# A change to a kernel

A Trainium2 kernel in raw Bass. Each change is traced through the code before it is run; then its result is given, and at the end why.

## The inputs

From the reference program:

~~~python
D_MODEL = 1024
BATCH = 1
SEQ = 512
DEPTH = 1
A_HEADS = 8
A_KV_HEADS = 2
A_HEAD_DIM = 64
WINDOW = 128
BLOCK = 128
N_BUCKETS = 32
MAX_DISTANCE = 128
B_HEADS = 4
B_KEY_DIM = 64
B_VAL_DIM = 128
B_RANK = 16
GATE_TAU = 16.0
CHUNK = 64
N_GROUPS = 4
EXPERTS_PER_GROUP = 8
TOP_K = 2
D_EXPERT = 256
EPS = 1e-6
NEG_INF = -1e30
IN_SPLITS = (
    A_HEADS * A_HEAD_DIM,
    A_KV_HEADS * A_HEAD_DIM,
    A_KV_HEADS * A_HEAD_DIM,
    B_HEADS * B_KEY_DIM,
    B_HEADS * B_KEY_DIM,
    B_HEADS * B_VAL_DIM,
    B_HEADS * B_VAL_DIM,
    B_RANK,
    D_MODEL,
    D_MODEL,
)
IN_WIDTH = sum(IN_SPLITS)
kernel_name = "hybrid_swa_gla_hier_moe_encoder"
_drawn_inputs = setup_inputs
def setup_inputs(seed: int = 0) -> dict:
    key = jax.random.key(seed)
    ks = jax.random.split(key, 22)
    f32 = jnp.float32
    def nrm(k, shape, scale):
        return jax.random.normal(k, shape, f32) * scale
    bk = B_HEADS * B_KEY_DIM
    return {
        "x": nrm(ks[0], (BATCH, SEQ, D_MODEL), 1.0),
        "w_in": nrm(ks[1], (DEPTH, D_MODEL, IN_WIDTH), D_MODEL ** -0.5),
        "rel_bias": nrm(ks[2], (N_BUCKETS, A_HEADS), 0.5),
        "attn_sink": nrm(ks[3], (DEPTH, A_HEADS), 0.5),
        "gla_wr_fwd": nrm(ks[4], (DEPTH, B_RANK, bk), B_RANK ** -0.5),
        "gla_br_fwd": nrm(ks[5], (DEPTH, bk), 0.1),
        "gla_wr_bwd": nrm(ks[6], (DEPTH, B_RANK, bk), B_RANK ** -0.5),
        "gla_br_bwd": nrm(ks[7], (DEPTH, bk), 0.1),
        "gla_norm": 1.0 + nrm(ks[8], (DEPTH, B_VAL_DIM), 0.01),
        "w_branch_a": nrm(ks[9], (DEPTH, A_HEADS * A_HEAD_DIM, D_MODEL), (A_HEADS * A_HEAD_DIM) ** -0.5),
        "w_branch_b": nrm(ks[10], (DEPTH, B_HEADS * B_VAL_DIM, D_MODEL), (B_HEADS * B_VAL_DIM) ** -0.5),
        "w_out": nrm(ks[11], (DEPTH, D_MODEL, D_MODEL), D_MODEL ** -0.5),
        "norm_mix": 1.0 + nrm(ks[12], (DEPTH, D_MODEL), 0.01),
        "norm_ffn": 1.0 + nrm(ks[13], (DEPTH, D_MODEL), 0.01),
        "router_group_w": nrm(ks[14], (DEPTH, D_MODEL, N_GROUPS), D_MODEL ** -0.5),
        "router_group_b": nrm(ks[15], (DEPTH, N_GROUPS), 0.01),
        "router_expert_w": nrm(ks[16], (DEPTH, D_MODEL, N_GROUPS * EXPERTS_PER_GROUP), D_MODEL ** -0.5),
        "router_expert_b": nrm(ks[17], (DEPTH, N_GROUPS * EXPERTS_PER_GROUP), 0.01),
        "expert_w_gate": nrm(ks[18], (DEPTH, N_GROUPS, EXPERTS_PER_GROUP, D_MODEL, D_EXPERT), D_MODEL ** -0.5),
        "expert_w_up": nrm(ks[19], (DEPTH, N_GROUPS, EXPERTS_PER_GROUP, D_MODEL, D_EXPERT), D_MODEL ** -0.5),
        "expert_w_down": nrm(ks[20], (DEPTH, N_GROUPS, EXPERTS_PER_GROUP, D_EXPERT, D_MODEL), D_EXPERT ** -0.5),
        "norm_final": 1.0 + nrm(ks[21], (D_MODEL,), 0.01),
    }
def setup_inputs(seed=0):
    import zlib
    import numpy as np
    out = dict(_drawn_inputs(seed))
    spreads = {}
    factors = {'attn_sink': 28.272,
     'gla_br_bwd': 2.861,
     'gla_norm': 17.917,
     'router_group_b': 44.267,
     'router_expert_b': 14.642,
     'norm_final': 30.056,
     'rel_bias': 2.855,
     'norm_ffn': 4.923}
    for name, (base, spread) in spreads.items():
        noise = np.random.default_rng([zlib.crc32(name.encode()), seed]).standard_normal(out[name].shape)
        drawn = base * np.exp(spread * noise) if base else spread * noise
        out[name] = __import__('jax').numpy.asarray(drawn.astype(out[name].dtype))
    for name, factor in factors.items():
        out[name] = (out[name] * factor).astype(out[name].dtype)
    return out
~~~

## The kernel

This version passes the check below. Parts that the changes do not touch are left out, as marked.

~~~python
import math
from contextlib import ExitStack
import numpy as np
import concourse.bass as bass
from concourse import mybir
F32 = mybir.dt.float32
F32R = mybir.dt.float32r
BF16 = mybir.dt.bfloat16
I32 = mybir.dt.int32
U32 = mybir.dt.uint32
ALU = mybir.AluOpType
ACT = mybir.ActivationFunctionType
AX = mybir.AxisListType.X
P = 128
SEQ = 512
D = 1024
NT = SEQ // P
KC = D // P
# ... lines 19 to 23 left out
GH, GK, GV, RANK = 4, 64, 128, 16
HALF = P // 2
TAU = 16.0
NG, NE = 4, 8
EXPERTS = NG * NE
FE = 256
# ... lines 30 to 36 left out
R_AT = BG_AT + GH * GV
NGRP = 4
GW = TOKW // NGRP
GATE_A, GATE_B = TOK0 + TOKW, TOK0 + TOKW + D
SLOTS = 64
PAIRS = EXPERTS // 2
LAST = PAIRS - 2
ROUNDS = SEQ // SLOTS
NOWHERE = 2 * SEQ * 2
_at = 0
CONST = {}
# ... lines 48 to 50 left out
    CONST[_name] = (_at, _at + _w)
# ... lines 52 to 89 left out
def hybrid_encoder(nc, x, w_in, rel_bias, attn_sink, wr_f, br_f, wr_b, br_b, gla_norm, w_a, w_b, w_out,
# ... lines 91 to 95 left out
    ctx = ExitStack()
    with ctx:
        def sb(name, shape, dt=F32):
            return ctx.enter_context(nc.sbuf_tensor(name, shape, dt))
        def sem(name):
            return ctx.enter_context(nc.semaphore(name))
        def place_at(at, name, width, dt=F32):
            with ExitStack() as gap:
# ... lines 104 to 116 stand in the diff
        row_norms = sb("row_norms", [P, 6, NT])
        ss, rstd, ss2, rstd2, ss3, rstd3 = (row_norms[:, i_, :] for i_ in range(6))
        softmax = sb("softmax", [P, 4, 2])
# ... lines 120 to 123 left out
        half = sb("half", [P, GH])
        lg = sb("lg", [P, NT, NG + EXPERTS])
        rs = sb("rs", [P, 8, NT])
# ... lines 127 to 132 stand in the diff
        wts = sb("wts", [P, 2, NT])
        ztab, gtab = sb("ztab", [P, P], I32), sb("gtab", [P, P], I32)
        zcol, gcolm = sb("zcol", [P, 3], I32), sb("gcolm", [P, 3], I32)
        cnt = sb("cnt", [1, EXPERTS + PAIRS])
        acti = sb("acti", [1, 116], I32)
        actf = sb("actf", [1, 116])
        WSLOT = 2 * (3 * D * FE) // P
        PART = WSLOT // 6
        XH, XL = 0, KC * 512
        YA = XL + KC * 512
# ... lines 143 to 167 left out
        JOBW = KC * GW
# ... lines 169 to 211 left out
        mgh, mgl = (v3(place_at(a_, n_, KC * 512, F32R), 512) for a_, n_ in ((XH, "merged_high"), (XL, "merged_low")))
        hn_st = v3(place_at(XL, "hn_st", NT * D), D)
# ... lines 214 to 219 stand in the diff
        sel = place_at(SMALL + NT * EXPERTS, "sel", 2 * NT * EXPERTS)[:, :].rearrange("p (k t e) -> p k t e", k=2, t=NT)
# ... lines 221 to 227 stand in the diff
        BOTH = HALF + NG + EXPERTS
        LT_BANK = {0: 0, 2: 2, 3: 4}
        both_halves = place_at(YA + 2 * WSLOT + D + SEQ, "both_halves", NG + EXPERTS)
# ... lines 231 to 244 left out
        for n_ in range(PAIRS):
# ... lines 246 to 263 left out
        zt = place_at(YA + WSLOT, "zt", NT * 2 * D)[:, :].rearrange("p (t w n) -> p t w n", t=NT, w=2)
        gfin = place_at(YA + WSLOT + NT * 2 * D, "gfin", D)[:, :]
        junk3 = place_at(YA + WSLOT + NT * 2 * D + D, "squares3", D)
        ylast = [[place_at(MG + (2 * i_ + j_) * D, f"ylast{i_}{j_}", D, F32R)[:, :] for j_ in range(2)] for i_ in range(2)]
        spare = YA + WSLOT + NT * 2 * D + 2 * D
# ... lines 269 to 279 stand in the diff
            mean_done ssA_done rstd_done xn_done xT_done xh_done xl_done q_hi q_lo k_hi k_lo tokp_done tok_out
            lg_done mx_done nmx_done exp_done norm_done pt_done ptT_out pv_done ya_hi ya_out
# ... lines 282 to 288 stand in the diff
            ly_hi ly_lo comb_done f_acc dve_step act_step pool_step""".split()
        s = {n: sem(n) for n in names}
# ... lines 291 to 302 left out
        def job_view(w, J):
            n = {"q": 256, "k": P, "tok": GW}[jobs[J][0]]
            at = (J % 2) * JOBW
# ... lines 306 to 355 left out
        FB, TB, SCB = (5, 6), (4, 0), (7, 1)
# ... lines 357 to 363 stand in the diff
                 ("scores", 1), ("turn", 2), ("cum", 3), ("F", 8), ("scores", 2), ("turn", 3), ("upd", 0), ("F", 9),
# ... lines 365 to 526 left out
        def _(pool):
# ... lines 528 to 563 left out
            def gather(t, n, k, prev, to=None):
                if prev:
                    pool.wait_ge(s["xt_done"], 2 * n)
                nc.gpsimd.tensor_copy(gcolm[:, k:k + 1], gtab[:, bass.ds(t, 1)]).then_inc(s["gcolm_done"], 1)
                pool.wait_ge(s["gcolm_done"], n)
                pool.sem_inc(s["pool_step"], 1)
                pool.indirect_dma_start(out=xg[k] if to is None else to, out_offset=None, in_=hn_dram,
                                        in_offset=bass.IndirectOffsetOnAxis(ap=gcolm[:, k:k + 1], axis=0),
                                        bounds_check=SEQ - 1, oob_is_err=False).then_inc(s[f"gathered{k}"], 16)
            def scatter(t, n, k):
                pool.wait_ge(s["y_outA"], n + 2)
                nc.gpsimd.tensor_copy(zcol[:, k:k + 1], ztab[:, bass.ds(t, 1)]).then_inc(s["zcol_done"], 1)
                pool.wait_ge(s["y_outD"], n + 2)
                pool.sem_inc(s["pool_step"], 1)
                pool.wait_ge(s["zcol_done"], n + 1)
                pool.sem_inc(s["pool_step"], 1)
                pool.indirect_dma_start(out=z_dram, out_offset=bass.IndirectOffsetOnAxis(ap=zcol[:, k:k + 1], axis=0),
                                        in_=y_sb, in_offset=None,
# ... lines 582 to 594 stand in the diff
                else:
# ... lines 596 to 600 left out
            for k in range(2):
# ... lines 602 to 607 stand in the diff
                    with pool.Fori(0, PAIRS) as j:
                        act_ = pool.value_load(acti[0:1, bass.ds(PAIRS * r + j, 1)], min_val=0, max_val=1)
                        with pool.If(act_ > 0):
                            dv = pool.snap(done, min_val=0, max_val=P)
                            n = LAST + dv
                            pool.wait_ge(s["xt_done"], 2 * n)
                            pool.sem_inc(s["pool_step"], 1)
                            gather(PAIRS + PAIRS * r + j, n + 2, 2, False)
                            scatter(PAIRS + PAIRS * r + j, n, 1)
                            pool.wait_ge(s["scattered1"], 16 * dv + 16 * (LAST // 2 + 1))
                            pool.sem_inc(s["pool_step"], 1)
                            pool.reg_add(done, done, 1)
            pool.sem_inc(s["moe_done"], 1)
# ... lines 621 to 627 left out
        def _(pe):
            mm = nc.tensor.matmul
            def tr(out_, in_):
                n = in_.shape[0]
                return nc.tensor.transpose(out_, in_, K["ident"][0:n, 0:n])
# ... lines 633 to 867 left out
            def keep_busy(n):
                for _ in range(n):
                    mm(bank[0][:, :], onesb[:, :], cst[:, IDENT:IDENT + 256].bitcast(BF16), start=True, stop=True, skip_group_check=True)
# ... lines 871 to 891 left out
                project(k, KC - 1).then_inc(s["wo_done"], 1)
# ... lines 893 to 899 stand in the diff
                pe.wait_ge(s["hnT_outA"], t1)
                pe.wait_ge(s["hnT_outD"], t1)
                ts = slice(t0 * P, t1 * P)
                for c in range(KC):
                    at = (c % 2) * HALF
                    ins = mm(bank[LT_BANK[t0]][at:at + NG + EXPERTS, ts], rw[:, c, :], hnT[:, c, ts],
                             start=(c < 2), stop=(c >= KC - 2), skip_group_check=True)
                ins.then_inc(s["rl_done"], 1)
            def token_major(t0, t1, n):
                pe.wait_ge(s["lt_out"], n)
                if n == 1:
                    pe.wait_ge(s["cb_done"], 5)
# ... lines 912 to 914 left out
                ins.then_inc(s["rl_done"], 1)
# ... lines 916 to 921 left out
            route(3, 4)
# ... lines 923 to 960 stand in the diff
                xv = xg[k].rearrange("p (q c) -> p c q", c=KC)
# ... lines 962 to 1009 left out
                down(n, *weights_of(n))
# ... lines 1011 to 1016 stand in the diff
                    with pe.Fori(0, PAIRS) as j:
                        act_ = pe.value_load(acti[0:1, bass.ds(PAIRS * r + j, 1)], min_val=0, max_val=1)
                        with pe.If(act_ > 0):
                            dv = pe.snap(done, min_val=0, max_val=P)
# ... lines 1021 to 1052 left out
            def last_down(i):
# ... lines 1054 to 1057 left out
                for f in range(2):
                    for j in range(2):
                        for e in range(2):
# ... lines 1061 to 1075 stand in the diff
            last_gate_up(0, 0)
            last_gate_up(0, 1)
            last_turn(1)
# ... lines 1079 to 1109 stand in the diff
            steps = [0]
            def step(ins):
                ins.then_inc(s["act_step"], 1)
                steps[0] += 1
                return steps[0]
            act.dma_start(g8, norm_mix.rearrange("(c p) -> c p", p=P)).then_inc(s["norm_in"], 16)
            for t in range(NT):
                act.wait_ge(s[f"rows_in{t}"], 16)
                A(junk[:, :], x_in[:, t, :], ACT.Square, accum_out=ss[:, t:t + 1]).then_inc(s["ssA_done"], 1)
                act.wait_ge(s["ssA_done"], t + 1)
                if t == 0:
                    act.wait_ge(s["gc_done"], 1)
                    A(gcol[:], bank[KC - 1][:, 0:KC], ACT.Copy).then_inc(s["gcol_done"], 1)
            def split_high(k):
                J = k // 2
# ... lines 1125 to 1129 left out
                for raw, h, _ in half_pieces(k):
                    ins_ = A(h, raw, ACT.Copy)
# ... lines 1132 to 1304 left out
            for u in range(NF + 2, len(units)):
                split_high2(u)
# ... lines 1307 to 1316 stand in the diff
                A(turned_lg[0:BOTH, t0 * P:t1 * P], bank[LT_BANK[t0]][0:BOTH, t0 * P:t1 * P], ACT.Copy).then_inc(s["lt_out"], 1)
            for t in range(3):
# ... lines 1319 to 1327 left out
            act.wait_ge(s["rexp_in"], 1)
            A(group_exp, group_exp, ACT.Exp).then_inc(s["rexp_done"], 1)
            act.wait_ge(s["rexp_in"], 2)
            A(rs[:, 6, :], rs[:, 6, :], ACT.Exp).then_inc(s["rexp_done"], 1)
            def x_evac(n):
                act.wait_ge(s["xt_done"], 2 * n + 1)
                A(xgT[:, 0:4, :], bank[0][:, :].rearrange("p (c n) -> p c n", c=4), ACT.Copy).then_inc(s["xgt_outA"], 1)
# ... lines 1335 to 1337 left out
            def y_evac(n, k, waits, weight):
# ... lines 1339 to 1341 left out
                A(y_sb[:, 0:512], bank[4][:, :], ACT.Copy, scale=weight).then_inc(s["y_outA"], 1)
            def act_body(n, k, waits, following=True):
                silu(n)
                if following:
                    x_evac(n + 1)
# ... lines 1347 to 1353 stand in the diff
                act_body(n, (n + 1) % 2, (n + 1) // 2 if n >= 1 else None, following=(n < LAST - 1))
            act.wait_ge(s["act_done"], 1)
            again = act.value_load(acti[0:1, (ROUNDS - 1) * PAIRS:(ROUNDS - 1) * PAIRS + 1], min_val=0, max_val=1)
            with act.If(again > 0):
                done = act.alloc_register("act_pairs_done")
                act.reg_mov(done, 0)
                with act.Fori(0, ROUNDS - 1) as r:
                    with act.Fori(0, PAIRS) as j:
                        act_ = act.value_load(acti[0:1, bass.ds(PAIRS * r + j, 1)], min_val=0, max_val=1)
                        with act.If(act_ > 0):
                            dv = act.snap(done, min_val=0, max_val=P)
# ... lines 1365 to 1371 stand in the diff
                act.wait_ge(s["lx_done"], 2 * i + 1)
                A(xgT[:, 0:4, :], bank[0][:, :].rearrange("p (c n) -> p c n", c=4), ACT.Copy).then_inc(s["lx_out"], 1)
# ... lines 1374 to 1384 left out
            last_high(0)
# ... lines 1386 to 1395 stand in the diff
            V = nc.vector
            steps = [0]
            def step(ins):
                ins.then_inc(s["dve_step"], 1)
                steps[0] += 1
                return steps[0]
            def link(ins):
                dve.wait_ge(s["dve_step"], step(ins))
            def bc(ap, n):
                return ap.unsqueeze(len(ap.shape)).to_broadcast(list(ap.shape) + [n])
            def scaled(t):
                dve.wait_ge(s["rstd_done"], t + 1)
                V.tensor_scalar(x_in[:, t, :], x_in[:, t, :], rstd[:, t:t + 1], None, ALU.mult).then_inc(s["xn_done"], 1)
            for t in range(NT):
                scaled(t)
            def split_low(k):
                dve.wait_ge(s["hi_done"], k + 1)
                for raw, h, l in half_pieces(k):
                    ins_ = V.tensor_tensor(l, raw, h.bitcast(F32), ALU.subtract)
# ... lines 1415 to 1451 left out
            V.tensor_copy(beforeb[:], K["before"]).then_inc(s["cb_done"], 1)
# ... lines 1453 to 1582 left out
                V.tensor_tensor(both_halves[:, :], K["ident"][:, 0:NG + EXPERTS], K["ident"][:, HALF:BOTH], ALU.add
                                ).then_inc(s["cb_done"], 1)
# ... lines 1585 to 1646 left out
            def residual(t):
                if t == 0:
                    dve.wait_ge(s["res_in"], 16 * NT)
                for n in range(2):
# ... lines 1651 to 1666 stand in the diff
                V.tensor_tensor(lg[:, t0:t1, :], bank[1 + t0][:, t0 * (NG + EXPERTS):t1 * (NG + EXPERTS)].rearrange(
                    "p (t n) -> p t n", n=NG + EXPERTS), rb[:].unsqueeze(1).to_broadcast([P, t1 - t0, NG + EXPERTS]), ALU.add
                    ).then_inc(s["rl_out"], 1)
# ... lines 1670 to 1714 left out
            V.tensor_tensor(shifted, g_lg, bc(gmax, NG), ALU.subtract).then_inc(s["rexp_in"], 1)
# ... lines 1716 to 1730 left out
            V.tensor_reduce(ex, gap, AX, ALU.add).then_inc(s["rexp_in"], 1)
            after(e_)
            link(V.tensor_tensor(one2, one2, bc(ekey, NE), ALU.is_equal))
            link(V.tensor_tensor(one2, one2, bc(g_hot, NE), ALU.mult))
            V.tensor_tensor(selb[:], sel[:, 0], sel[:, 1], ALU.add).then_inc(s["selb_done"], 1)
# ... lines 1736 to 1742 stand in the diff
            V.tensor_scalar(pi[:, 2, :], number, 3, SLOTS, ALU.logical_shift_right, ALU.bitwise_and)
            V.tensor_scalar(pi[:, 4, :], number, 10, PAIRS - 1, ALU.logical_shift_right, ALU.bitwise_and)
            V.tensor_scalar(pi[:, 1, :], number, SLOTS - 1, None, ALU.bitwise_and)
            link(V.tensor_scalar(pi[:, 3, :], number, 2, (ROUNDS - 1) * PAIRS, ALU.logical_shift_right, ALU.bitwise_and))
            u_ = step(V.tensor_tensor(pi[:, 1, :], pi[:, 1, :], pi[:, 2, :], ALU.bitwise_or))
            l_ = step(V.tensor_tensor(pf[:, 1, :], pi[:, 3, :], pi[:, 4, :], ALU.add))
# ... lines 1749 to 1776 stand in the diff
            def hidden(n):
                dve.wait_ge(s["silu2_done"], n + 1)
                V.tensor_tensor(h_sb, h_silu, bank[2][:, FE:2 * FE], ALU.mult).then_inc(s["h_done"], 1)
            def h_evac(n):
                dve.wait_ge(s["ht_done"], n + 1)
                V.tensor_copy(hT, bank[3][:, 0:2 * P].rearrange("p (j n) -> p j n", j=2)).then_inc(s["hTs_done"], 1)
            def y_evac(n, k, waits, weight):
# ... lines 1784 to 1786 left out
                V.tensor_scalar(y_sb[:, 512:1024], bank[5][:, :], weight, None, ALU.mult).then_inc(s["y_outD"], 1)
            def dve_body(n, k, waits, following=True):
                hidden(n)
                if following:
                    x_evac(n + 1)
# ... lines 1792 to 1798 stand in the diff
            x_evac(0)
            dve.wait_ge(s["rexp_done"], 1)
            link(V.tensor_reduce(gsum, shifted, AX, ALU.add))
            dve.wait_ge(s["rexp_done"], 2)
            link(V.tensor_scalar(w1, ex, 1.0, None, ALU.add))
# ... lines 1804 to 1814 stand in the diff
            link(V.tensor_tensor(actf[:, 0:nr].rearrange("p (r j) -> p r j", j=PAIRS),
                                 cnt[:, EXPERTS:].unsqueeze(1).to_broadcast([1, ROUNDS - 1, PAIRS]),
                                 K["thr"][0:1, :].rearrange("p (r j) -> p r j", j=PAIRS), ALU.is_gt))
            link(V.tensor_reduce(actf[:, nr:nr + 1], actf[:, 0:nr], AX, ALU.max))
            V.tensor_copy(acti[:, 0:nr + 1], actf[:, 0:nr + 1]).then_inc(s["act_done"], 1)
            for n in range(LAST):
# ... lines 1821 to 1826 stand in the diff
                    with dve.Fori(0, PAIRS) as j:
                        act_ = dve.value_load(acti[0:1, bass.ds(PAIRS * r + j, 1)], min_val=0, max_val=1)
                        with dve.If(act_ > 0):
                            dv = dve.snap(done, min_val=0, max_val=P)
# ... lines 1831 to 1837 stand in the diff
                            dve.reg_add(done, done, 1)
# ... lines 1839 to 1843 left out
                    V.tensor_scalar(owner[:, i, tt * P:(tt + 1) * P], K["iota"], rel4[:, i, tt:tt + 1], None, ALU.is_equal
                                    ).then_inc(s["ltab_done"], 1)
            def last_hidden(i):
                dve.wait_ge(s["lsilu_done"], i + 1)
                V.tensor_tensor(h_sb, h_silu, bank[2][:, FE:2 * FE], ALU.mult).then_inc(s["lh_done"], 1)
# ... lines 1849 to 1851 left out
            def last_low(i, f):
                dve.wait_ge(s["ly_hi"], 2 * i + f + 1)
                cols = slice(f * 512, (f + 1) * 512)
                V.scalar_tensor_tensor(out=ylast[i][1][:, cols], in0=bank[4 + f][:, :], scalar=wtab[:, LAST + i:LAST + i + 1],
                                       in1=ylast[i][0][:, cols].bitcast(F32), op0=ALU.mult, op1=ALU.subtract).then_inc(s["ly_lo"], 1)
            def accumulate(n, t, f, at):
                cols = slice(f * 512, (f + 1) * 512)
                dve.wait_ge(s["comb_done"], n)
                V.tensor_tensor(x2[:, t, cols], x2[:, t, cols], bank[at][:, :], ALU.add).then_inc(s["f_acc"], 1)
# ... lines 1861 to 1866 left out
            V.tensor_reduce(two_rows, K["ident"].rearrange("p (c w) -> p c w", w=2), AX, ALU.add).then_inc(s["ltab_done"], 1)
            last_hidden(0)
            last_x(1)
# ... lines 1870 to 1889 stand in the diff
            last_low(1, 1)
            dve.wait_ge(s["dve_step"], first_rows)
            final_acc(0)
            dve.wait_ge(s["dve_step"], final_add(1))
# ... lines 1894 to 1902 stand in the diff
        "router_expert_w", "router_expert_b", "expert_w_gate", "expert_w_up", "expert_w_down", "norm_final"]
# ... lines 1904 to 1922 left out
~~~

## The check

Each version is built for the chip and then run in the instruction-level simulator with its race detector on. The run must end, and the outputs must be finite and agree with the reference within bounds. A version can fail by a data race, a semaphore race, a deadlock, NaN or inf, wrong values, a read of memory that it has not written, or a refusal by the build. The simulator fills memory that was never written with NaN and refuses most reads of bytes that still belong to an earlier tile.

## Change 1, to the kernel above

~~~diff
--- before.py
+++ after.py
@@ -104,13 +104,10 @@
                 if at:
                     gap.enter_context(nc.sbuf_tensor(f"below_{name}", [P, at], F32))
                 return gap.enter_context(nc.sbuf_tensor(name, [P, width], dt))
-        tokens_at = place_at(0, "tokens_at", 2 * NT * P, F32R)[:, :].rearrange("p (k n) -> p k n", k=2 * NT)
-        weights_at = place_at(0, "weights_at", 2 * NT * P)[:, :].rearrange("p (k n) -> p k n", k=2 * NT)
         rw = sb("rw", [P, KC, NG + EXPERTS])
         gn = sb("gn", [P, GV])
         cst = sb("cst", [P, CONST_W])
         K = {n: cst[:, a:b] for n, (a, b) in CONST.items()}
-        assert KC * (NG + EXPERTS) + GV + CONST["ident"][0] >= 2 * NT * P
         rb = sb("rb", [P, NG + EXPERTS])
         sink = sb("sink", [P, HEADS])
         gcol = sb("gcol", [P, KC])
@@ -127,6 +124,7 @@
         selb = sb("selb", [P, NT, EXPERTS], BF16)
         beforeb, onesb = sb("beforeb", [P, P], BF16), sb("onesb", [P, P], BF16)
         place = sb("place", [P, 2 * NT])
+        by_pair = sb("by_pair", [P, 2 * NT, PAIRS], F32R)[:, :, :]
         pi = sb("pi", [P, 5, 2 * NT], I32)
         UNIT = float(2 ** 23)
         pf = sb("pf", [P, 2, 2 * NT])
@@ -214,6 +212,7 @@
         gffn = place_at(YA + 2 * WSLOT, "gffn", D)[:, :]
         x2 = v3(place_at(YB, "x2", NT * D), D)
         hnT = v3(place_at(0, "hnT", KC * 512), 512)
+        TURNED = ((0, 1), (2, 3), (4, 5), (3, 5))
         hot = place_at(D, "hot", 2 * NT * P, F32R)[:, :].rearrange("p (k n) -> p k n", k=2 * NT)
         SMALL = XL
         ra = place_at(SMALL, "ra", NT * EXPERTS)[:, :].rearrange("p (t e) -> p t e", t=NT)
@@ -221,7 +220,7 @@
         r4 = place_at(SMALL + 3 * NT * EXPERTS, "r4", 6 * NT * NE)[:, :].rearrange("p (k t i) -> p k t i", k=6, t=NT)
         group_exp = place_at(SMALL + 960, "group_exp", NT * NG)[:, :].rearrange("p (t i) -> p t i", t=NT)
         assert 3 * NT * EXPERTS + 6 * NT * NE <= 768
-        first_in = place_at(SMALL + 768, "first_tokens_in", 4 * NT, F32R)[:, :].rearrange("p (k i) -> p k i", i=2)
+        by_weight = lg[:].rearrange("p t n -> p (t n)")[:, 0:2 * NT * PAIRS].rearrange("p (k j) -> p k j", k=2 * NT)
         pair_base = actf[:, 0:EXPERTS // 2].bitcast(BF16)
         unit_base = actf[:, EXPERTS // 2:EXPERTS // 2 + 1].bitcast(BF16)
         turned_lg = place_at(YA + 2 * WSLOT + D, "turned_logits", SEQ)
@@ -269,11 +268,21 @@
         owner = v3(place_at(spare, "owner", 2 * SEQ, F32R), SEQ)
         two_rows = place_at(spare + 2 * SEQ, "two_rows", P // 2)[:, :]
         assert spare + 2 * SEQ + P // 2 <= YA + 2 * WSLOT
+        hot2 = place_at(spare, "hot2", 2 * NT * P, F32R)[:, :].rearrange("p (k n) -> p k n", k=2 * NT)
+        tokens_at, weights_at = (place_at(spare + 2 * NT * P, n_, 2 * NT * P, dt_)[:, :].rearrange("p (k n) -> p k n", k=2 * NT)
+                                 for n_, dt_ in (("tokens_at", F32R), ("weights_at", F32)))
+        dealt2 = place_at(YA + WSLOT + NT * 2 * D, "dealt_slots2", P)[:, :]
+        assert spare + 4 * NT * P <= YA + 2 * WSLOT
+        TABLE, WEIGHTS = slice(256, 384), slice(384, 512)
         wtab = place_at(SMALL + 768 + 4 * NT, "slot_weights", P)[:, :]
         dealt = place_at(SMALL + 768 + 4 * NT, "dealt_slots", P)[:, :]
         lastw = place_at(SMALL + 768 + 4 * NT + P, "last_tokens", 3 + 2 * NT)
         tokf, rel4, wcol = lastw[:, 0:2], v3(lastw[:, 2:2 + 2 * NT], NT), lastw[:, 2 + 2 * NT:3 + 2 * NT]
-        bank = [ctx.enter_context(nc.psum_tensor(f"bank{i}", [P, 512], F32)) for i in range(8)]
+        bank = [ctx.enter_context(nc.psum_tensor(f"bank{i}", [P, 512], F32)) for i in range(6)]
+        last_rows = ctx.enter_context(nc.psum_tensor("last_rows", [P, D], F32))
+        bank += [last_rows[:, 0:512], last_rows[:, 512:D]]
+        def rows_of(t):
+            return x2[:, t, :] if t < NT - 1 else last_rows[:, :]
         names = """ident_in const_in norm_in onehot_in small_in rows_in0 rows_in1 rows_in2 rows_in3 v_out toep_in res_in gain_in
             raw1_in0 raw1_in1 hi_done lo_done w_used mh_done ml_done
             v_done vrow_done gc_done gcol_done
@@ -282,7 +291,7 @@
             rt_done lr_hi lr_lo z_done abs_done ln_done la_done dk_done dec_done cum_done ecum_done kd_done
             gt_done gt_out kt_out sc_done sc_out s_zero u_done u_out st_done o_done o_sq silu_done yt_in yt_done yb_hi yb_out
             gate_done br_done sig_done mul_done merged out_used wo_done x2_done hn_done hn_out
-            hT_done hnT_outA hnT_outD rl_done lt_out rl_out rexp_in rexp_done selb_done cb_done rank_done hot_done first_done tab_done cnt_done tabs_done act_done
+            hT_done hnT_outA hnT_outD rl_done lt_out rl_out rexp_in rexp_done selb_done cb_done rank_done hot_done first_done cnt_done tabs_done act_done
             xg_zero zcol_done gathered0 gathered1 gathered2 xt_done xgt_outA xgt_outD gate_in0 gate_in1 gate_in2 gate_in3 up_in0 up_in1 up_in2 up_in3 down_in0 down_in1 down_in2 down_in3 g_done u2_done silu2_done h_done ht_done hTs_done dn_done
             y_outA y_outD scattered0 scattered1 gcolm_done moe_done f_add f_last out_done
             lx_done lx_out lu_last lsilu_done lh_done lht_done lhT_done ldn_done ltab_done ws_done ws_out
@@ -357,7 +366,6 @@
         ZB = (2, 3, 7, 1)
         EARLY = {31: (0, 0), 32: (0, 1), 34: (1, 0), 35: (1, 1)}
         EARLY_END = {32: 0, 35: 1}
-        ACC = ((6, 7, 0, 1), (2, 3, 4, 5))
         PLAN = ([("z", 0), ("z", 1), ("half", 2), ("z", 2), ("z", 3), ("F", 2), ("F", 3), ("F", 4),
                  ("dk", 0), ("dk", 1), ("cum", 0), ("half", 5), ("dk", 2), ("dk", 3), ("F", 5),
                  ("turn", 0), ("cum", 1), ("F", 6), ("scores", 0), ("turn", 1), ("cum", 2), ("F", 7),
@@ -582,13 +590,12 @@
                                         bounds_check=2 * SEQ - 1, oob_is_err=False).then_inc(s[f"scattered{k}"], 16)
             def first_gather(k):
                 pool.indirect_dma_start(out=xg[k], out_offset=None, in_=hn_dram,
-                                        in_offset=bass.IndirectOffsetOnAxis(ap=gcolm[:, k:k + 1], axis=0),
+                                        in_offset=bass.IndirectOffsetOnAxis(ap=gtab[:, k:k + 1], axis=0),
                                         bounds_check=SEQ - 1, oob_is_err=False).then_inc(s[f"gathered{k}"], 16)
             pool.wait_ge(s["gcolm_done"], 1)
             first_gather(0)
             pool.wait_ge(s["xt_done"], 2)
             first_gather(1)
-            pool.wait_ge(s["tabs_done"], 1)
             for n in range(LAST):
                 if n + 2 < PAIRS - 1:
                     gather(n + 2, n + 2, n % 2, True)
@@ -602,6 +609,8 @@
                 pool.wait_ge(s[f"scattered{k}"], 16 * (LAST // 2))
             again = pool.value_load(acti[0:1, (ROUNDS - 1) * PAIRS:(ROUNDS - 1) * PAIRS + 1], min_val=0, max_val=1)
             with pool.If(again > 0):
+                pool.wait_ge(s["tabs_done"], 1)
+                pool.sem_inc(s["pool_step"], 1)
                 done = pool.alloc_register("pool_pairs_done")
                 pool.reg_mov(done, 0)
                 with pool.Fori(0, ROUNDS - 1) as r:
@@ -893,7 +902,9 @@
             def turn_hn(t):
                 pe.wait_ge(s["hn_done"], t + 1)
                 for c in range(KC):
-                    ins = tr(bank[2 * t + c // 4][:, (c % 4) * P:(c % 4 + 1) * P], hn_st[:, t, c * P:(c + 1) * P])
+                    if t == NT - 1 and c % 4 == 0:
+                        pe.wait_ge(s["hnT_outD"], 2 + c // 4)
+                    ins = tr(bank[TURNED[t][c // 4]][:, (c % 4) * P:(c % 4 + 1) * P], hn_st[:, t, c * P:(c + 1) * P])
                     if c % 4 == 3:
                         ins.then_inc(s["hT_done"], 1)
             def route(t0, t1):
@@ -923,38 +934,45 @@
             token_major(2, 3, 2)
             token_major(3, 4, 3)
             pe.wait_ge(s["cb_done"], 5)
-            mm(bank[7][:, 0:NT * EXPERTS], onesb[0:1, :], pair_base.unsqueeze(1).to_broadcast([1, NT, EXPERTS]),
+            mm(bank[5][:, 0:NT * EXPERTS], onesb[0:1, :], pair_base.unsqueeze(1).to_broadcast([1, NT, EXPERTS]),
                start=True, stop=False, skip_group_check=True)
-            mm(bank[7][:, 0:NT * EXPERTS], onesb[0:1, :], unit_base[:, 0:1].to_broadcast([1, NT * EXPERTS]),
+            mm(bank[5][:, 0:NT * EXPERTS], onesb[0:1, :], unit_base[:, 0:1].to_broadcast([1, NT * EXPERTS]),
                start=False, stop=False, skip_group_check=True)
             keep_busy(22)
             pe.wait_ge(s["selb_done"], 1)
             for t in range(NT):
                 for u in range(t + 1):
-                    ins = mm(bank[7][:, t * EXPERTS:(t + 1) * EXPERTS], (beforeb if u == t else onesb)[:, :], selb[:, u, :],
+                    ins = mm(bank[5][:, t * EXPERTS:(t + 1) * EXPERTS], (beforeb if u == t else onesb)[:, :], selb[:, u, :],
                              start=False, stop=(u == t), skip_group_check=True)
             ins.then_inc(s["rank_done"], 1)
             for u in range(NT):
-                ins = mm(bank[5][0:1, 0:EXPERTS], onesb[:, 0:1], selb[:, u, :], start=(u == 0), stop=(u == NT - 1),
+                ins = mm(bank[4][0:1, P:P + EXPERTS], onesb[:, 0:1], selb[:, u, :], start=(u == 0), stop=(u == NT - 1),
                          skip_group_check=True)
             ins.then_inc(s["cnt_done"], 1)
             keep_busy(11)
+            pe.wait_ge(s["rl_out"], 2)
             for k in range(2 * NT):
                 pe.wait_ge(s["hot_done"], k + 1)
-                ins = mm(bank[6][:, 0:2], hot[:, k, :], first_in[:, k, :], start=(k == 0), stop=(k == 2 * NT - 1))
+                ins = mm(bank[3][:, TABLE][:, 0:PAIRS], hot[:, k, :], by_pair[:, k, :], start=(k == 0), stop=(k == 2 * NT - 1),
+                         skip_group_check=True)
             ins.then_inc(s["first_done"], 1)
-            for k in range(2 * NT):
-                pe.wait_ge(s["hot_done"], 2 * NT + k + 1)
-                ins = mm(bank[4][:, 0:P], hot[:, k, :], tokens_at[:, k, :], start=(k == 0), stop=(k == 2 * NT - 1))
-                if k < 2 * NT - 1:
-                    keep_busy(1)
-            ins.then_inc(s["tab_done"], 1)
             def slot_weights():
-                pe.wait_ge(s["gcolm_done"], 1)
+                pe.wait_ge(s["hTs_done"], 1)
+                pe.wait_ge(s["hot_done"], 2 * NT + 1)
                 for k in range(2 * NT):
-                    pe.wait_ge(s["hot_done"], 4 * NT + k + 1)
-                    ins_ = mm(bank[6][:, 0:P], hot[:, k, :].bitcast(F32), weights_at[:, k, :], start=(k == 0),
-                              stop=(k == 2 * NT - 1))
+                    ins_ = mm(bank[3][:, WEIGHTS][:, 0:PAIRS], hot[:, k, :].bitcast(F32), by_weight[:, k, :], start=(k == 0),
+                              stop=(k == 2 * NT - 1), skip_group_check=True)
+                ins_.then_inc(s["ws_done"], 1)
+            def later_tables():
+                pe.wait_ge(s["hot_done"], 6 * NT + 1)
+                for k in range(2 * NT):
+                    ins_ = mm(bank[3][:, TABLE], hot2[:, k, :], tokens_at[:, k, :], start=(k == 0), stop=(k == 2 * NT - 1),
+                              skip_group_check=True)
+                ins_.then_inc(s["first_done"], 1)
+                pe.wait_ge(s["hot_done"], 8 * NT + 1)
+                for k in range(2 * NT):
+                    ins_ = mm(bank[3][:, WEIGHTS], hot2[:, k, :].bitcast(F32), weights_at[:, k, :], start=(k == 0),
+                              stop=(k == 2 * NT - 1), skip_group_check=True)
                 ins_.then_inc(s["ws_done"], 1)
             def turn_x(n, k, loads):
                 pe.wait_ge(s[f"gathered{k}"], 16 * loads)
@@ -1011,6 +1029,7 @@
             pe.wait_ge(s["act_done"], 1)
             again = pe.value_load(acti[0:1, (ROUNDS - 1) * PAIRS:(ROUNDS - 1) * PAIRS + 1], min_val=0, max_val=1)
             with pe.If(again > 0):
+                later_tables()
                 done = pe.alloc_register("pe_pairs_done")
                 pe.reg_mov(done, 0)
                 with pe.Fori(0, ROUNDS - 1) as r:
@@ -1061,15 +1080,15 @@
                             ins = mm(bank[4 + f][e * SLOTS:(e + 1) * SLOTS, :], hT[:, j, e * SLOTS:(e + 1) * SLOTS],
                                      dn[e][:, j, f * 512:(f + 1) * 512], start=(j == 0), stop=(j == 1), skip_group_check=True)
                     ins.then_inc(s["ldn_done"], 1)
-            def to_tokens(i, f, tt, first):
+            def to_tokens(i, f, tt, at, first):
                 pe.wait_ge(s["ly_lo"], 2 * i + f + 1)
                 for q_ in range(2):
-                    ins = mm(bank[ACC[i if f == 0 else 0][tt]][:, :], owner[:, i, tt * P:(tt + 1) * P],
+                    ins = mm(bank[at][:, :], owner[:, i, tt * P:(tt + 1) * P],
                              ylast[i][q_][:, f * 512:(f + 1) * 512], start=(first and q_ == 0), stop=(q_ == 1), skip_group_check=True)
                 return ins
-            def rows_to_tokens(tt, f):
+            def rows_to_tokens(tt, f, at):
                 for h in range(2):
-                    ins = mm(bank[ACC[1 - f][tt]][h * P // 2:(h + 1) * P // 2, :], two_rows, zt[:, tt, h, f * 512:(f + 1) * 512],
+                    ins = mm(bank[at][h * P // 2:(h + 1) * P // 2, :], two_rows, zt[:, tt, h, f * 512:(f + 1) * 512],
                              start=False, stop=True, skip_group_check=True)
                 return ins
             last_turn(0)
@@ -1079,31 +1098,37 @@
             last_turn_h(0)
             last_down(0)
             pe.wait_ge(s["ltab_done"], NT)
-            for tt in range(NT):
-                to_tokens(0, 0, tt, True).then_inc(s["comb_done"], 1)
+            to_tokens(0, 0, 0, 0, True).then_inc(s["comb_done"], 1)
+            to_tokens(0, 0, 1, 1, True).then_inc(s["comb_done"], 1)
+            to_tokens(0, 0, 3, 6, False)
             last_gate_up(1, 0)
+            pe.wait_ge(s["f_acc"], 1)
+            to_tokens(0, 0, 2, 0, True).then_inc(s["comb_done"], 1)
+            pe.wait_ge(s["f_acc"], 2)
+            to_tokens(0, 1, 0, 1, True).then_inc(s["comb_done"], 1)
+            to_tokens(0, 1, 3, 7, False)
             last_gate_up(1, 1)
-            def second_half(tt):
-                pe.wait_ge(s["f_acc"], tt + 1)
-                to_tokens(0, 1, tt, True)
-            second_half(0)
-            second_half(1)
+            pe.wait_ge(s["f_acc"], 3)
+            to_tokens(0, 1, 1, 0, True).then_inc(s["comb_done"], 1)
+            pe.wait_ge(s["f_acc"], 4)
+            to_tokens(0, 1, 2, 1, True).then_inc(s["comb_done"], 1)
             last_turn_h(1)
-            second_half(2)
-            second_half(3)
             last_down(1)
             pe.wait_ge(s["ltab_done"], 2 * NT + 1)
-            for f in range(2):
-                for tt in range(NT):
-                    if f == 0 and tt >= 2:
-                        pe.wait_ge(s["ly_lo"], tt + 1)
-                    ins = to_tokens(1, f, tt, f == 0)
-                    if tt < 2:
-                        ins.then_inc(s["comb_done"], 1)
-            for tt in range(2, NT):
+            to_tokens(1, 0, 0, 2, True).then_inc(s["comb_done"], 1)
+            to_tokens(1, 0, 1, 3, True).then_inc(s["comb_done"], 1)
+            pe.wait_ge(s["f_acc"], 5)
+            to_tokens(1, 0, 2, 0, True)
+            to_tokens(1, 0, 3, 6, False)
+            pe.wait_ge(s["f_acc"], 6)
+            to_tokens(1, 1, 0, 1, True).then_inc(s["comb_done"], 1)
+            to_tokens(1, 1, 1, 4, True).then_inc(s["comb_done"], 1)
+            to_tokens(1, 1, 2, 5, True)
+            to_tokens(1, 1, 3, 7, False)
+            for tt, banks in ((2, (0, 5)), (3, (6, 7))):
                 pe.wait_ge(s[f"rows_in{tt}"], 32)
                 for f in range(2):
-                    rows_to_tokens(tt, f).then_inc(s["comb_done"], 1)
+                    rows_to_tokens(tt, f, banks[f]).then_inc(s["comb_done"], 1)
         @block.scalar
         def _(act):
             A = nc.scalar.activation
@@ -1307,10 +1332,10 @@
             act.wait_ge(s["ml_done"], KC)
             def row_squares(t):
                 act.wait_ge(s["x2_done"], 2 * (t + 1))
-                A(hn_st[:, t, :], x2[:, t, :], ACT.Square, accum_out=ss2[:, t:t + 1]).then_inc(s["ssA_done"], 1)
+                A(hn_st[:, t, :], rows_of(t), ACT.Square, accum_out=ss2[:, t:t + 1]).then_inc(s["ssA_done"], 1)
             def turned_rows(t):
                 act.wait_ge(s["hT_done"], 2 * t + 1)
-                A(hnT[:, 0:4, t * P:(t + 1) * P], bank[2 * t][:, :].rearrange("p (c n) -> p c n", c=4), ACT.Copy
+                A(hnT[:, 0:4, t * P:(t + 1) * P], bank[TURNED[t][0]][:, :].rearrange("p (c n) -> p c n", c=4), ACT.Copy
                   ).then_inc(s["hnT_outA"], 1)
             def turned_logits(t0, t1, routed):
                 act.wait_ge(s["rl_done"], routed)
@@ -1347,7 +1372,7 @@
                 if n == 0:
                     act.wait_ge(s["ws_out"], 1)
                 y_evac(n, k, waits, wtab[:, n:n + 1])
-            act.wait_ge(s["tab_done"], 1)
+            act.wait_ge(s["first_done"], 1)
             act.sem_inc(s["y_outA"], 1)
             x_evac(0)
             for n in range(LAST):
@@ -1365,7 +1390,7 @@
                             n = LAST + dv
                             x_evac(n)
                             silu(n)
-                            act.wait_ge(s["ws_out"], dv + 2)
+                            act.wait_ge(s["ws_out"], dv + 3)
                             y_evac(n, 1, dv + LAST // 2, wcol)
                             act.reg_add(done, done, 1)
             def last_x(i):
@@ -1386,10 +1411,13 @@
             last_silu(1)
             last_high(1)
             for t in range(NT):
-                act.wait_ge(s["f_acc"], NT + 2 * (t + 1))
+                if t < NT - 1:
+                    act.wait_ge(s["f_acc"], 6 + 2 * (t + 1))
+                else:
+                    act.wait_ge(s["comb_done"], 14)
                 if t >= 1:
                     act.wait_ge(s["ssA_done"], 2 * NT + t)
-                act.wait_ge(s["act_step"], step(A(junk3[:, :], x2[:, t, :], ACT.Square, accum_out=ss3[:, t:t + 1])))
+                act.wait_ge(s["act_step"], step(A(junk3[:, :], rows_of(t), ACT.Square, accum_out=ss3[:, t:t + 1])))
                 A(rstd3[:, t:t + 1], ss3[:, t:t + 1], ACT.Copy, scale=1.0 / D, bias=EPS).then_inc(s["ssA_done"], 1)
         @block.vector
         def _(dve):
@@ -1651,16 +1679,17 @@
                     k = 2 * t + n
                     dve.wait_ge(s["wo_done"], k + 1)
                     cols = slice(n * 512, (n + 1) * 512)
-                    V.tensor_tensor(x2[:, t, cols], x2[:, t, cols], bank[k][:, :], ALU.add).then_inc(s["x2_done"], 1)
+                    V.tensor_tensor(x2[:, t, cols] if t < NT - 1 else bank[k][:, :], x2[:, t, cols], bank[k][:, :], ALU.add
+                                    ).then_inc(s["x2_done"], 1)
             def normed(t):
                 dve.wait_ge(s["rstd_done"], 2 * NT + t + 1)
                 if t == 0:
                     dve.wait_ge(s["gain_in"], 16)
-                V.scalar_tensor_tensor(out=hn_st[:, t, :], in0=x2[:, t, :], scalar=rstd2[:, t:t + 1], in1=gffn,
+                V.scalar_tensor_tensor(out=hn_st[:, t, :], in0=rows_of(t), scalar=rstd2[:, t:t + 1], in1=gffn,
                                        op0=ALU.mult, op1=ALU.mult).then_inc(s["hn_done"], 1)
             def router_in(t):
                 dve.wait_ge(s["hT_done"], 2 * t + 2)
-                V.tensor_copy(hnT[:, 4:8, t * P:(t + 1) * P], bank[2 * t + 1][:, :].rearrange("p (c n) -> p c n", c=4)
+                V.tensor_copy(hnT[:, 4:8, t * P:(t + 1) * P], bank[TURNED[t][1]][:, :].rearrange("p (c n) -> p c n", c=4)
                               ).then_inc(s["hnT_outD"], 1)
             def router_out(t0, t1, turned):
                 dve.wait_ge(s["rl_done"], turned)
@@ -1736,7 +1765,7 @@
             V.tensor_copy(dealt.rearrange("p (x e l) -> p x e l", l=4, e=8),
                           K["iota"].rearrange("p (x l e) -> p x e l", l=4, e=8))
             dve.wait_ge(s["rank_done"], 1)
-            link(V.tensor_tensor(sel[:], sel[:], bank[7][:, 0:NT * EXPERTS].rearrange("p (t e) -> p t e", t=NT).unsqueeze(1)
+            link(V.tensor_tensor(sel[:], sel[:], bank[5][:, 0:NT * EXPERTS].rearrange("p (t e) -> p t e", t=NT).unsqueeze(1)
                                  .to_broadcast([P, 2, NT, EXPERTS]), ALU.mult))
             link(V.tensor_reduce(place[:].rearrange("p (k t) -> p k t", k=2), sel[:], AX, ALU.add))
             number = place[:].bitcast(I32)
@@ -1749,28 +1778,40 @@
             after(u_)
             u_ = step(V.tensor_tensor(pi[:, 1, :], pi[:, 1, :], pi[:, 4, :], ALU.bitwise_xor))
             after(l_)
-            l_ = step(V.tensor_tensor(first_in, K["iota"][:, 0:2].unsqueeze(1).to_broadcast([P, 2 * NT, 2]), bc(pf[:, 1, :], 2),
-                                      ALU.is_equal))
+            l_ = step(V.tensor_tensor(by_pair, K["iota"][:, 0:PAIRS].unsqueeze(1).to_broadcast([P, 2 * NT, PAIRS]),
+                                      bc(pf[:, 1, :], PAIRS), ALU.is_equal))
             after(u_)
             u_ = step(V.tensor_copy(pf[:, 0, :], pi[:, 1, :]))
             dve.wait_ge(s["wo_done"], 2 * NT)
             after(l_)
-            for w in range(2):
-                ks = slice(w * NT, (w + 1) * NT)
-                V.tensor_tensor(first_in[:, ks, :], first_in[:, ks, :].bitcast(F32), bc(K["tokval"][:, 0:NT], 2), ALU.mult)
+            V.tensor_tensor(by_pair, by_pair, bc(K["tokval"], PAIRS), ALU.mult)
             after(u_)
             for w in range(2):
                 ks = slice(w * NT, (w + 1) * NT)
                 V.tensor_tensor(hot[:, ks, :], dealt.unsqueeze(1).to_broadcast([P, NT, P]), bc(pf[:, 0, ks], P),
                                 ALU.is_equal).then_inc(s["hot_done"], NT)
             dve.wait_ge(s["first_done"], 1)
-            V.tensor_scalar(gcolm[:, 0:2], bank[6][:, 0:2], float(NOWHERE), 0.5, ALU.add, ALU.mult).then_inc(s["gcolm_done"], 1)
-            for k in range(2 * NT):
-                V.tensor_scalar(tokens_at[:, k, :], K["iota"], pf[:, 1, k:k + 1], K["tokval"][:, k:k + 1],
-                                ALU.is_equal, ALU.mult).then_inc(s["hot_done"], 1)
-            dve.wait_ge(s["tab_done"], 1)
-            link(V.tensor_scalar(ztab[:], bank[4][:, 0:P], float(NOWHERE), None, ALU.add))
-            V.tensor_scalar(gtab[:], ztab[:], 1, None, ALU.logical_shift_right).then_inc(s["tabs_done"], 1)
+            link(V.tensor_scalar(ztab[:, 0:PAIRS], bank[3][:, TABLE][:, 0:PAIRS], float(NOWHERE), None, ALU.add))
+            V.tensor_scalar(gtab[:, 0:PAIRS], ztab[:, 0:PAIRS], 1, None, ALU.logical_shift_right).then_inc(s["gcolm_done"], 1)
+            def later_tables():
+                later = slice(PAIRS, P)
+                link(V.tensor_copy(dealt2.rearrange("p (x e l) -> p x e l", l=4, e=8),
+                                   K["iota"].rearrange("p (x l e) -> p x e l", l=4, e=8)))
+                for w in range(2):
+                    ks = slice(w * NT, (w + 1) * NT)
+                    V.tensor_tensor(hot2[:, ks, :], dealt2.unsqueeze(1).to_broadcast([P, NT, P]), bc(pf[:, 0, ks], P),
+                                    ALU.is_equal).then_inc(s["hot_done"], NT)
+                for k in range(2 * NT):
+                    V.tensor_scalar(tokens_at[:, k, :], K["iota"], pf[:, 1, k:k + 1], K["tokval"][:, k:k + 1],
+                                    ALU.is_equal, ALU.mult).then_inc(s["hot_done"], 1)
+                dve.wait_ge(s["first_done"], 2)
+                link(V.tensor_scalar(ztab[:, later], bank[3][:, TABLE][:, later], float(NOWHERE), None, ALU.add))
+                V.tensor_scalar(gtab[:, later], ztab[:, later], 1, None, ALU.logical_shift_right).then_inc(s["tabs_done"], 1)
+                for k in range(2 * NT):
+                    V.tensor_scalar(weights_at[:, k, :], K["iota"], pf[:, 1, k:k + 1],
+                                    wts[:, k // NT, k % NT:k % NT + 1], ALU.is_equal, ALU.mult).then_inc(s["hot_done"], 1)
+                dve.wait_ge(s["ws_done"], 2)
+                V.tensor_copy(wtab[:, later], bank[3][:, WEIGHTS][:, later]).then_inc(s["ws_out"], 1)
             def x_evac(n):
                 dve.wait_ge(s["xt_done"], 2 * n + 2)
                 V.tensor_copy(xgT[:, 4:8, :], bank[1][:, :].rearrange("p (c n) -> p c n", c=4)).then_inc(s["xgt_outD"], 1)
@@ -1792,7 +1833,7 @@
                 h_evac(n)
                 if n == 0:
                     dve.wait_ge(s["ws_done"], 1)
-                    V.tensor_copy(wtab, bank[6][:, 0:P]).then_inc(s["ws_out"], 1)
+                    V.tensor_copy(wtab[:, 0:PAIRS], bank[3][:, WEIGHTS][:, 0:PAIRS]).then_inc(s["ws_out"], 1)
                     dve.wait_ge(s["ws_out"], 1)
                 y_evac(n, k, waits, wtab[:, n:n + 1])
             dve.sem_inc(s["y_outD"], 1)
@@ -1804,11 +1845,11 @@
             link(V.tensor_tensor(w1, w1, gsum, ALU.mult))
             link(V.reciprocal(wts[:, 0, :], w1))
             link(V.tensor_tensor(wts[:, 1, :], wts[:, 0, :], ex, ALU.mult))
-            for k in range(2 * NT):
-                V.tensor_scalar(weights_at[:, k, :], K["iota"], pf[:, 1, k:k + 1],
-                                wts[:, k // NT, k % NT:k % NT + 1], ALU.is_equal, ALU.mult).then_inc(s["hot_done"], 1)
+            link(V.tensor_tensor(by_weight, K["iota"][:, 0:PAIRS].unsqueeze(1).to_broadcast([P, 2 * NT, PAIRS]),
+                                      bc(pf[:, 1, :], PAIRS), ALU.is_equal))
+            V.tensor_tensor(by_weight, by_weight, bc(wts[:].rearrange("p w t -> p (w t)"), PAIRS), ALU.mult).then_inc(s["hot_done"], 1)
             dve.wait_ge(s["cnt_done"], 1)
-            link(V.tensor_copy(cnt[:, 0:EXPERTS], bank[5][0:1, 0:EXPERTS]))
+            link(V.tensor_copy(cnt[:, 0:EXPERTS], bank[4][0:1, P:P + EXPERTS]))
             evenodd = cnt[:, 0:EXPERTS].rearrange("p (j e) -> p e j", e=2)
             link(V.tensor_tensor(cnt[:, EXPERTS:], evenodd[:, 0, :], evenodd[:, 1, :], ALU.max))
             nr = (ROUNDS - 1) * PAIRS
@@ -1821,6 +1862,7 @@
                 dve_body(n, (n + 1) % 2, (n + 1) // 2 if n >= 1 else None, following=(n < LAST - 1))
             again = dve.value_load(acti[0:1, nr:nr + 1], min_val=0, max_val=1)
             with dve.If(again > 0):
+                later_tables()
                 done = dve.alloc_register("dve_pairs_done")
                 dve.reg_mov(done, 0)
                 with dve.Fori(0, ROUNDS - 1) as r:
@@ -1831,7 +1873,7 @@
                             n = LAST + dv
                             x_evac(n)
                             V.tensor_copy(wcol, wtab[:, bass.ds(PAIRS + PAIRS * r + j, 1)]).then_inc(s["ws_out"], 1)
-                            dve.wait_ge(s["ws_out"], dv + 2)
+                            dve.wait_ge(s["ws_out"], dv + 3)
                             hidden(n)
                             h_evac(n)
                             y_evac(n, 1, dv + LAST // 2, wcol)
@@ -1870,20 +1912,24 @@
             last_turned(0)
             last_low(0, 0)
             last_low(0, 1)
-            for t in range(NT):
-                accumulate(t + 1, t, 0, ACC[0][t])
+            accumulate(1, 0, 0, 0)
+            accumulate(2, 1, 0, 1)
+            accumulate(3, 2, 0, 0)
+            accumulate(4, 0, 1, 1)
             last_hidden(1)
             last_turned(1)
+            accumulate(5, 1, 1, 0)
+            accumulate(6, 2, 1, 1)
             def final_add(t):
                 dve.wait_ge(s["f_add"], t + 1)
-                dve.wait_ge(s["f_acc"], NT)
+                dve.wait_ge(s["f_acc"], 6)
                 return step(V.tensor_tensor(x2[:, t, :], x2[:, t, :], zt[:, t, 0, :], ALU.add))
             def final_acc(t):
                 for f in range(2):
-                    accumulate(NT + (2 * f + t if t < 2 else 2 * t + f) + 1, t, f, ACC[1 - f][t])
+                    accumulate(((7, 9), (8, 10), (11, 12))[t][f], t, f, ((2, 1), (3, 4), (0, 5))[t][f])
             def final_norm(t):
                 dve.wait_ge(s["rstd_done"], 3 * NT + t + 1)
-                V.scalar_tensor_tensor(out=x2[:, t, :], in0=x2[:, t, :], scalar=rstd3[:, t:t + 1], in1=gfin,
+                V.scalar_tensor_tensor(out=x2[:, t, :], in0=rows_of(t), scalar=rstd3[:, t:t + 1], in1=gfin,
                                        op0=ALU.mult, op1=ALU.mult).then_inc(s["f_last"], 1)
             last_low(1, 0)
             first_rows = final_add(0)
@@ -1894,9 +1940,7 @@
             final_acc(1)
             final_acc(2)
             dve.wait_ge(s["gain_in"], 32)
-            final_norm(0)
-            final_acc(3)
-            for t in range(1, NT):
+            for t in range(NT):
                 final_norm(t)
 _INS = ["x", "w_in", "rel_bias", "attn_sink", "gla_wr_fwd", "gla_br_fwd", "gla_wr_bwd", "gla_br_bwd", "gla_norm",
         "w_branch_a", "w_branch_b", "w_out", "norm_mix", "norm_ffn", "router_group_w", "router_group_b",
~~~

### Trace

1. The diff, in order.
- The early `tokens_at` and `weights_at` overlays and their assert go. `by_pair` [P, 8, 16] F32R is added (512 B). `TURNED` is added.
- `first_in` is replaced; `by_weight` overlays `lg` (128 of 144 words).
- `hot2`, `tokens_at`, `weights_at` and `dealt2` go near `spare`. `TABLE` and `WEIGHTS` are the upper halves of a bank.
- `bank[6]` and `bank[7]` become halves of `last_rows`, and `rows_of(3)` reads it.
- `tab_done` and `ACC` are removed.
- Pool: the first gathers index `gtab`; the `tabs_done` wait moves into the If.
- PE: turn banks change, rank goes to bank 5, counts to bank 4, tables to bank 3; `later_tables` is new; the last combine is reordered.
- ACT: the squares source, turned bank, `first_done`, `dv + 3` and final waits change.
- DVE: the residual into PSUM, tables, weights, accumulate order and final norms change.

2. Row 3 in PSUM. `residual(3)` has `out` and `in1` = `bank[6]` or `bank[7]`, and `in0` = x2 in SBUF. That is one PSUM input and an fp32 write, which is legal. `row_squares(3)` waits `x2_done` 8 and reads both banks; the Trainium skill's advanced-details page says one instruction may read several PSUM banks. `normed(3)` takes one PSUM tensor plus `gffn` in SBUF. Legal.

3. Turned rows. Banks are t=0 (0,1), t=1 (2,3), t=2 (4,5), t=3 (3,5). At t=3, c=0 waits `hnT_outD` 2, so DVE has read bank 3; c=4 waits 3, so bank 5 has been read. ACT later reads bank 3 through `TURNED[3][0]`, DVE bank 5. `route(3, 4)` waits both counters at 4 before `token_major(2, 3, 2)` writes bank 3, columns 72:108. The left-out PE and DVE order around `turn_hn(3)` cannot be checked for a cycle.

4. Rank and counts. Rank writes bank 5 after `route(3, 4)`, so `hnT_outD` 4 covers its last read. Counts go to bank 4, columns 128:160, partition 0, in the bank of the turned logits of `route(3, 4)` at 384:512. Are those logits still needed? The matmul follows `selb_done`, which DVE raises after consuming `lg`, so they are already out. DVE copies the counts before `hidden(0)`, while `down(0)` needs `hT`, hence later. DVE reads rank in bank 5 before the same point.

5. Table of round 0. `by_pair` = (iota[0:16] == pf1), linked through `after(l_)`, times `tokval`. `tokval` is indexed at k up to 7 elsewhere, so eight columns exist; its exact width is left out. The second op reads F32R without a bitcast; the Trainium skill does not forbid it, and the values are 0 and 1. PE waits `hot_done` up to 8, and DVE adds 4 + 4. `ztab` = sum + 2048: an empty slot gives 2048, `gtab` 1024, above both bounds checks. `tokval` now keeps the choice bit, which the scatter needs and the shift drops for the gather.

6. Pool. `gcolm_done` rises to 1 after the linked `ztab` and then `gtab`. `first_gather` uses `gtab[:, k:k+1]`. `gather(2, 2, 0, True)` copies, bringing the count to 2, and waits 2; n=15 reaches 15. `scatter(0)` reads `ztab[:, 0]`, complete before that increment. The unconditional code touches columns 0 to 15 only. Inside the If, `tabs_done` is raised by DVE's `later_tables`.

7. Weights. `by_weight` overwrites `lg` after its last printed use; both steps are ordered by `link`, and `(w t)` matches k = w·4 + t. `hot_done` becomes 9 = 2·NT + 1. `slot_weights` waits `hTs_done` 1, so bank 3 is not being read by `h_evac(0)`. Could that deadlock? Only if its call precedes the turn of h for pair 0; the call is left out. DVE does `h_evac(0)` before waiting `ws_done`, which fits the new wait. DVE then waits `ws_out` 1, and `hidden(1)` precedes any turn into bank 3 again. Columns 14 and 15 needed by `last_low` are in the 16 copied.

8. The repeat branch. Counts: 9 + 8 = 17, + 8 = 25 = 6·NT + 1, + 8 = 33 = 8·NT + 1. `weights_at` shares bytes with `tokens_at`, but `first_done` 2 precedes it. One gap: `V.tensor_copy(wtab[:, later], ...)` makes `ws_out` 2, and the `wcol` copy reads that range with no wait on 2 between them; only `x_evac` intervenes, and its `xt_done` does not imply it. The Trainium skill says a DVE read after write wants a semaphore. The new overlays also lie in weight slot 1, whose prefetches are unseen.
Is the branch entered? It needs an expert with more than 64 rows. The mean is 1024/32 = 32, with a spread near 5.5; the scaled biases (about 0.44 and 0.15) are small beside logits of spread about 5. Entry is improbable.

9. Bits of banks 6 and 7. `to_tokens(0, 0, 3, 6, False)` adds with `start=False` onto DVE-written rows. The Trainium skill's PSUM page says VectorE writes leave the bits alone, and it warns that a seed survives only where they are set. The output projections set them over the full bank; later printed writers use banks 0 to 5 only, so no start clears them. f=0 goes to 6, f=1 to 7, matching columns of `last_rows`.

10. Combine, by hand.
- Combs 1 to 6: t0f0 bank 0, t1f0 bank 1, t2f0 bank 0 (after `f_acc` 1), t0f1 bank 1 (after 2), t1f1 bank 0 (after 3), t2f1 bank 1 (after 4). DVE's `accumulate` calls name the same t, f and banks.
- DVE runs four accumulates before `last_hidden(1)`; PE needs only `f_acc` 4 before `last_turn_h(1)`. No cycle.
- Second part: comb 7 bank 2, 8 bank 3, 9 bank 1 (after `f_acc` 6), 10 bank 4, 11 bank 0, 12 bank 5, then 13 and 14. Banks 2 and 3 are free by `ly_lo` 3, banks 4 and 5 by `ly_lo` 4.
- `final_acc` uses (7,9) on (2,1), (8,10) on (3,4), (11,12) on (0,5). All agree.

11. Finish. `f_acc` reaches 8, 10, 12, which are ACT's waits for t = 0, 1, 2. For t=3 ACT waits `comb_done` 14; matmuls finish in order, so bank 6 is complete too. `final_norm(3)` follows through `rstd_done`, reads PSUM and writes `x2[:, 3, :]`. Row 3 needs no `final_add`: `two_rows` sums both choices, as for row 2.

12. Weighing. The only fault seen is the unlinked `wtab` read in a branch that these inputs hardly reach. Residual doubts are unseen call positions, 512 B of space and the F32R operand. The riskiest new access is the accumulation onto row 3 in banks 6 and 7, closed by `start=False` together with every other start staying in banks 0 to 5. A pass is forecast.

Verdict before the run: it passes the check (chance of passing: 80 in 100).

### Result

The version deadlocked.

~~~text
DeadlockException: Deadlock detected!
simulate(): machine quiescent with 33 timeline(s) still parked — deadlock:
  core 0 I-4001: parked on SemWait { wait: SyncWait { sync_type: semaphore, id: 241, ant_name: Some("lh_done"), wait_mode: sem_ge_imm, wait_value: Some(1), wait_reg: None }, receive_overhead_ns: 29 }
  core 0 I-467: parked on SemWait { wait: SyncWait { sync_type: semaphore, id: 235, ant_name: Some("f_last"), wait_mode: sem_ge_imm, wait_value: Some(1), wait_reg: None }, receive_overhead_ns: 0 }
  core 0 I-4926: parked on SemWait { wait: SyncWait { sync_type: semaphore, id: 244, ant_name: Some("ldn_done"), wait_mode: sem_ge_imm, wait_value: Some(1), wait_reg: None }, receive_overhead_ns: 8 }
[cut]
~~~

## Trying a fix

The printed lines show one wait at `lh_done` 1, one at `ldn_done` 1 and one at `f_last` 1; the message is cut before a DVE wait. `last_hidden(0)` on DVE raises `lh_done`, so DVE is likely parked earlier, at a `dve_step` wait in left-out lines. `link` counts `steps[0]` while the code is built. Change 1 puts two `link` calls of `later_tables()` inside `with dve.If(again > 0)`. When the branch is skipped, `dve_step` misses two increments, yet every later target includes them; even `first_rows` is out of reach. The repair must order the branch without that build-time count. `tabs_done` is raised only there, so it can count three operations, with Pool waiting for 3. The same branch also lacks a wait at `ws_out` 2 before `wcol` reads `wtab`.

~~~diff
--- before.py
+++ after.py
@@ -610,5 +610,5 @@
             again = pool.value_load(acti[0:1, (ROUNDS - 1) * PAIRS:(ROUNDS - 1) * PAIRS + 1], min_val=0, max_val=1)
             with pool.If(again > 0):
-                pool.wait_ge(s["tabs_done"], 1)
+                pool.wait_ge(s["tabs_done"], 3)
                 pool.sem_inc(s["pool_step"], 1)
                 done = pool.alloc_register("pool_pairs_done")
@@ -1796,6 +1796,7 @@
             def later_tables():
                 later = slice(PAIRS, P)
-                link(V.tensor_copy(dealt2.rearrange("p (x e l) -> p x e l", l=4, e=8),
-                                   K["iota"].rearrange("p (x l e) -> p x e l", l=4, e=8)))
+                V.tensor_copy(dealt2.rearrange("p (x e l) -> p x e l", l=4, e=8),
+                              K["iota"].rearrange("p (x l e) -> p x e l", l=4, e=8)).then_inc(s["tabs_done"], 1)
+                dve.wait_ge(s["tabs_done"], 1)
                 for w in range(2):
                     ks = slice(w * NT, (w + 1) * NT)
@@ -1806,5 +1807,6 @@
                                     ALU.is_equal, ALU.mult).then_inc(s["hot_done"], 1)
                 dve.wait_ge(s["first_done"], 2)
-                link(V.tensor_scalar(ztab[:, later], bank[3][:, TABLE][:, later], float(NOWHERE), None, ALU.add))
+                V.tensor_scalar(ztab[:, later], bank[3][:, TABLE][:, later], float(NOWHERE), None, ALU.add).then_inc(s["tabs_done"], 1)
+                dve.wait_ge(s["tabs_done"], 2)
                 V.tensor_scalar(gtab[:, later], ztab[:, later], 1, None, ALU.logical_shift_right).then_inc(s["tabs_done"], 1)
                 for k in range(2 * NT):
@@ -1813,4 +1815,5 @@
                 dve.wait_ge(s["ws_done"], 2)
                 V.tensor_copy(wtab[:, later], bank[3][:, WEIGHTS][:, later]).then_inc(s["ws_out"], 1)
+                dve.wait_ge(s["ws_out"], 2)
             def x_evac(n):
                 dve.wait_ge(s["xt_done"], 2 * n + 2)
~~~

With the branch skipped, `steps[0]` and `dve_step` agree again, so the later DVE waits can be met. With it taken, `tabs_done` counts 1, 2, 3 in DVE order and Pool waits for the last; `ws_out` 2 precedes the first `wcol` copy. No space is added. The risks are a left-out waiter on `tabs_done`, which a skipped branch never raises, and a fault in the new last combine that the deadlock hid. A pass is more likely than not. Chance of passing: 77 in 100.

The patched version passed the check.

The pass bears out the build-time count as the cause, and the patch cures it; it was not run on a chip. The place where DVE parked stays a guess at left-out lines. The branch was likely skipped, so neither its new order nor the wait at `ws_out` 2 is shown to work by the pass, and no hunk was tested alone. No part of the change is given up. Leaving out the build-time count is not the only repair: two increments of `dve_step` on the path that skips the branch would also make the counts agree, though that was not tried.

## Why change 1 failed

A wait target counted while the program is built is met on every run only if every path to that wait raises the semaphore by at least the counted amount. The rule comes from the code: `steps[0] += 1` ignores a runtime `If`. A chip would hang too, since the Trainium skill's page on debugging hangs lists unsatisfiable semaphore waits as a cause. Before the change, the printed DVE lines in the branch used `then_inc` on counters such as `ws_out`, never `link`.

The trace in hindsight. Step 8 went wrong. Its counts of `hot_done` hold for the branch taken, and entry may well be improbable, but it treated that as removing risk. It never asked what skipping the branch does to the two `link` calls in `later_tables()`. Steps 10 and 11 walked the ending without recounting `dve_step`, and step 12 named no fault but the `wtab` read and wrongly forecast a pass. A slip without effect is in step 1: `TABLE` and `WEIGHTS` are the third and fourth quarters of a bank, not its upper halves.

The missing wait that step 8 names for `wtab` is truly missing, but the trace weighed only the wait of the `x_evac` that stands between the two lines, not its copy. `x_evac(n)` puts a DVE copy between the `wtab[:, later]` write and the `wcol` read, and the Trainium skill's Vector engine page measured one intervening DVE operation as removing the stale read. The patched version adds the wait all the same, which gives the order a semaphore to rest on. Whether the checker would object without it is not shown, if the branch was skipped as the deadlock indicates.

To carry over. When instructions move into a runtime `If`, check each helper they call for a count kept at build time, and recompute the waits after the branch for the case where it is skipped.
